# A change to a kernel

A Trainium2 kernel in Tile. Each change is traced through the code before it is run; then its result is given, and at the end why.

## The inputs

From the reference program:

~~~python
D_MODEL = 1024
BATCH = 1
SEQ = 512
DEPTH = 1
CHUNK = 64
Q_BLOCK = 128
N_META = 16
SB_HEADS = 8
SB_HEAD_DIM = 64
GLA_HEADS = 4
GLA_HEAD_DK = 128
GLA_HEAD_DV = 256
GATE_RANK = 16
GATE_TAU = 16.0
D_FF = 2816
CONV_W = 3
N_BRANCHES = 2
EPS = 1e-6
SB_WIDTH = SB_HEADS * SB_HEAD_DIM
GLA_K_WIDTH = GLA_HEADS * GLA_HEAD_DK
GLA_V_WIDTH = GLA_HEADS * GLA_HEAD_DV
IN_WIDTHS = (SB_WIDTH, SB_WIDTH, SB_WIDTH, GLA_K_WIDTH, GLA_K_WIDTH, GLA_V_WIDTH, GLA_V_WIDTH, GATE_RANK, N_BRANCHES * D_MODEL)
IN_TOTAL = 3 * SB_WIDTH + 2 * GLA_K_WIDTH + 2 * GLA_V_WIDTH + GATE_RANK + N_BRANCHES * D_MODEL
kernel_name = "hybrid_stickbreak_gla_convffn_block"
_drawn_inputs = setup_inputs
def setup_inputs(seed: int = 0) -> dict:
    key = jax.random.key(seed)
    ks = jax.random.split(key, 20)
    f32 = jnp.float32
    def nrm(k, shape, scale):
        return jax.random.normal(k, shape, f32) * scale
    def gain(k, n):
        return 1.0 + 0.02 * jax.random.normal(k, (DEPTH, n), f32)
    return {
        "x": nrm(ks[0], (BATCH, SEQ, D_MODEL), 1.0),
        "meta_tokens": nrm(ks[1], (N_META, D_MODEL), 1.0),
        "norm_mix_pre": gain(ks[2], D_MODEL),
        "w_in": nrm(ks[3], (DEPTH, D_MODEL, IN_TOTAL), D_MODEL ** -0.5),
        "w_gk_up": nrm(ks[4], (DEPTH, GATE_RANK, GLA_K_WIDTH), GATE_RANK ** -0.5),
        "b_gk": nrm(ks[5], (DEPTH, GLA_K_WIDTH), 0.1),
        "gla_head_norm": gain(ks[6], GLA_HEAD_DV),
        "w_sb_out": nrm(ks[7], (DEPTH, SB_WIDTH, D_MODEL), SB_WIDTH ** -0.5),
        "w_gla_out": nrm(ks[8], (DEPTH, GLA_V_WIDTH, D_MODEL), GLA_V_WIDTH ** -0.5),
        "w_o": nrm(ks[9], (DEPTH, D_MODEL, D_MODEL), D_MODEL ** -0.5),
        "norm_mix_post": gain(ks[10], D_MODEL),
        "norm_ffn_pre": gain(ks[11], D_MODEL),
        "w_ffn_up": nrm(ks[12], (DEPTH, D_MODEL, D_FF), D_MODEL ** -0.5),
        "w_ffn_gate": nrm(ks[13], (DEPTH, D_MODEL, D_FF), D_MODEL ** -0.5),
        "conv_w": nrm(ks[14], (DEPTH, CONV_W, D_FF), CONV_W ** -0.5),
        "conv_b": nrm(ks[15], (DEPTH, D_FF), 0.02),
        "w_ffn_down": nrm(ks[16], (DEPTH, D_FF, D_MODEL), D_FF ** -0.5),
        "norm_ffn_post": gain(ks[17], D_MODEL),
    }
def setup_inputs(seed=0):
    import zlib
    import numpy as np
    out = dict(_drawn_inputs(seed))
    spreads = {}
    factors = {'gla_head_norm': 4.892,
     'norm_mix_post': 3.547,
     'norm_ffn_pre': 3.407,
     'conv_b': 4.79,
     'norm_ffn_post': 4.973}
    for name, (base, spread) in spreads.items():
        noise = np.random.default_rng([zlib.crc32(name.encode()), seed]).standard_normal(out[name].shape)
        drawn = base * np.exp(spread * noise) if base else spread * noise
        out[name] = __import__('jax').numpy.asarray(drawn.astype(out[name].dtype))
    for name, factor in factors.items():
        out[name] = (out[name] * factor).astype(out[name].dtype)
    return out
~~~

## The kernel

This version passes the check below. Parts that the changes do not touch are left out, as marked.

~~~python
import math
from contextlib import ExitStack
import concourse.bass as bass
import concourse.tile as tile
from concourse import mybir
from concourse.masks import make_identity
from concourse._compat import with_exitstack
F32 = mybir.dt.float32
F32R = mybir.dt.float32r
I32 = mybir.dt.int32
AF = mybir.ActivationFunctionType
ALU = mybir.AluOpType
PSUM = bass.MemoryType.PSUM
P = 128
D = 1024
KT = D // P
NM = 16
SEQ = 512
T = NM + SEQ
SPLIT = 272
T0 = 14
TQ = T - T0
ALL = ((0, SPLIT), (SPLIT, T))
LATE = ((T0, SPLIT), (SPLIT, T))
OUTS = ((0, SPLIT - T0), (SPLIT - T0, TQ))
FFNS = ((0, 256), (256, TQ))
SBH, SBD = 8, 64
GH, GK, GV = 4, 128, 256
RANK = 16
FF = 2816
FT = FF // P
EPS = 1e-6
SET_LN_EXP = 6
C_SBQ, C_SBK, C_SBV = 0, 512, 1024
C_GQ, C_GK, C_GV, C_GR, C_LR = 1536, 2048, 2560, 3584, 4608
C_MSB, C_MGLA = 4624, 5648
CHUNKS = [(0, 128), (128, 128), (256, 128), (384, 128), (512, 16)]
WARM = 6
EASY = 4
EARLY = 3
WIDE, LEVELS = (64, 32), (16, 8, 4, 2, 1)
KB, QB = 32, 16
@with_exitstack
def block_kernel(ctx: ExitStack, tc: tile.TileContext, x, meta_tokens, norm_mix_pre, w_in, w_gk_up, b_gk,
# ... lines 45 to 53 left out
    psm = ctx.enter_context(tc.tile_pool(name="psm", bufs=2, space=PSUM))
    pss = ctx.enter_context(tc.tile_pool(name="pss", bufs=2, space=PSUM))
    cst = ctx.enter_context(tc.tile_pool(name="cst", bufs=1))
    wp = ctx.enter_context(tc.tile_pool(name="wp", bufs=3))
    def mmt(name):
        return psm.tile([P, 1024], F32, tag="mm", name=name)
    def pst(name, tag="s"):
        return pss.tile([P, 512], F32, tag=tag, name=name)
    def f32(ap):
        return ap.bitcast(F32)
    last_raw = [None]
    def load_w(src, nk, name, hi_out=None, lo_out=None, lo_eng=pool, into=None):
        ncol = src.shape[-1]
        raw = wp.tile([P, nk, ncol], F32, tag="raw", name=f"raw_{name}")
        sp.dma_start(raw, src)
        last_raw[0] = raw
        if hi_out is None:
            hi_out = (into or wp).tile([P, nk, ncol], F32R, tag="wh", name=f"wh_{name}", bufs=2)
            lo_out = (into or wp).tile([P, nk, ncol], F32R, tag="wl", name=f"wl_{name}", bufs=2)
        act.copy(hi_out, raw)
        if lo_eng is None:
            return raw, hi_out, lo_out
        lo_eng.tensor_tensor(out=lo_out, in0=raw, in1=f32(hi_out), op=ALU.subtract)
        return hi_out, lo_out
    def cols(w, c0, n=P):
        return w[:, c0 : c0 + n].rearrange("(k p) m -> p k m", p=P)
    def wrows(w, k0, nk, c0, c1):
        return w[k0 * P : (k0 + nk) * P, c0:c1].rearrange("(k p) m -> p k m", p=P)
    last_pr = [None]
    def proj(w, xh, xl, segs, name, apart=False, only=None, pt=None, by_part=False):
        wh, wl = w
        nk, m = wh.shape[1], wh.shape[2]
        (l0, l1), (_, l2) = segs
# ... lines 87 to 93 left out
        for grp in ([[s] for s in segs] if apart else [segs]):
            for n, (k, a, b) in enumerate(steps):
                for dst, lo, hi in grp:
                    last_pr[0] = pe.matmul(dst, a[:, k, :], b[:, k, lo:hi], start=n == 0, stop=n == len(steps) - 1)
        return pt if begins else pt[:m, 512 - l1 + l0 : 512 + l2 - l1]
    last_exp = [None]
    last_r = [None]
    def rstd_of(pl, ss, n, name, between=None, rest=None):
        shp = list(ss.shape)
        r0 = pl.tile(shp, F32, tag=f"rs_r{shp[1]}", name=f"r0_{name}")
        act.activation(r0, ss, AF.Ln, scale=1.0 / n, bias=rest[0] if rest else epst[: shp[0]])
        last_exp[0] = act.activation(r0, r0, AF.Exp, scale=-0.5)
        v = pl.tile(shp, F32, tag=f"rs_v{shp[1]}", name=f"v_{name}")
# ... lines 107 to 109 left out
        a = pl.tile(shp, F32, tag=f"rs_a{shp[1]}", name=f"a_{name}")
# ... lines 111 to 117 left out
    last_low = [None]
    def split(hi, lo, src):
        act.copy(hi, src)
        last_low[0] = dve.tensor_tensor(out=lo, in0=src, in1=f32(hi), op=ALU.subtract)
    def split_v(hi, lo, src):
        dve.tensor_copy(hi, src)
        return dve.tensor_tensor(out=lo, in0=src, in1=f32(hi), op=ALU.subtract)
    def tables(n):
        return act.add_instruction(mybir.InstLoadActFuncSet(
            act_func_set_id=n, name=nc.get_next_instruction_name(), engine=mybir.EngineType.Activation, ins=[], outs=[]))
    def sigmoid(pl, x, m, nm, bufs=1, tag="lse", out=None):
        e = pl.tile(list(x.shape), F32, tag=tag, name=f"lse{nm}", bufs=bufs)
# ... lines 130 to 134 left out
        if m is not None:
            dve.tensor_tensor(out=e, in0=m, in1=e, op=ALU.subtract)
        else:
            dve.scalar_tensor_tensor(out=e, in0=x, scalar=0.0, in1=e, op0=ALU.min, op1=ALU.subtract)
        out = e if out is None else out
        act.activation(out, e, AF.Exp)
        return out
    epst = cst.tile([P, 1], F32, name="epst")
    dve.memset(epst, EPS)
    tables(SET_LN_EXP)
    ident = cst.tile([P, P], F32, name="ident")
    make_identity(nc, ident)
    p00 = ExitStack()
    p0c = p00.enter_context(tc.tile_pool(name="p0c", bufs=1, side="right"))
    tri = cst.tile([P, P], F32R, name="tri")
    neg1 = cst.tile([P, P], F32R, name="neg1")
    ucum = cst.tile([P, P], F32, name="ucum")
    tmpc = p0c.tile([P, P], F32, name="tmpc")
    pool.memset(tmpc, -1.0)
    pool.tensor_copy(neg1, tmpc)
    pool.affine_select(out=tmpc, in_=tmpc, compare_op=ALU.is_ge, fill=0.0, base=0, pattern=[[-1, P]], channel_multiplier=1)
    pool.tensor_copy(tri, tmpc)
    pool.memset(ucum, 1.0 / 16.0)
    pool.affine_select(out=ucum, in_=ucum, compare_op=ALU.is_ge, fill=0.0, base=0, pattern=[[1, P]], channel_multiplier=-1)
    ghT = cst.tile([P, 2], F32, name="ghT")
    cw = cst.tile([P, 4, FT], F32, name="cw")
    p1 = ExitStack()
    ph = p1.enter_context(tc.tile_pool(name="ph", bufs=1))
    hnh = ph.tile([P, KT, T], F32R, name="hnh")
    hnl = ph.tile([P, KT, T], F32R, name="hnl")
    gT = cst.tile([P, KT], F32, name="gT")
    g1T = cst.tile([P, KT], F32, name="g1T")
    g2T = cst.tile([P, KT], F32, name="g2T")
    mT = cst.tile([P, NM - T0, KT], F32, name="mT")
    last_yg = [None]
    last_hi = [None]
    def split_g(pl, hi, lo, src, g, nm, lo_eng=dve):
        y = pl.tile([P, *src.shape[1:]], F32, tag="yg", name=f"yg{nm}", bufs=4)
        last_yg[0] = dve.tensor_tensor(out=y, in0=src, in1=g.unsqueeze(2).broadcast_to(list(src.shape)), op=ALU.mult)
        last_hi[0] = act.copy(hi, y)
        return lo_eng.tensor_tensor(out=lo, in0=y, in1=f32(hi), op=ALU.subtract)
    with tc.tile_pool(name="p0", bufs=2, side="right") as p0:
        xts = {i: p0.tile([P, D], F32, name=f"xt{i}", bufs=1) for i in range(1, 5)}
        xm = p0.tile([P, P], F32, name="xm", bufs=1)
        g8 = p0.tile([KT, P], F32, name="g8", bufs=1)
        for i in (1, 2):
            sp.dma_start(xts[i], x[(i - 1) * P : i * P, :])
        sp.dma_start(g8, norm_mix_pre[0].rearrange("(k p) -> k p", p=P))
        sp.dma_start(xm, meta_tokens.rearrange("t (k p) -> (t k) p", p=P))
        def warm(n, nm):
            tp = pst(f"warm{nm}", "z")
            for _ in range(n):
                pe.matmul(tp[:, :P], ident, ident, start=True, stop=True)
        warm(10, 0)
        tp = pst("g")
        pe.transpose(tp[:, :KT], g8, ident[:KT, :KT])
        act.copy(gT, tp[:, :KT])
        same = p0.tile([P, P], F32, name="same", bufs=1)
        pool.memset(same, 1.0)
        sv = same.rearrange("p (t k) -> p t k", k=KT)
        pool.affine_select(out=sv, in_=sv, compare_op=ALU.is_ge, fill=0.0, base=0, pattern=[[-KT, NM], [0, KT]], channel_multiplier=1)
        sel = pool.affine_select(out=sv, in_=sv, compare_op=ALU.is_ge, fill=0.0, base=KT - 1, pattern=[[KT, NM], [0, KT]], channel_multiplier=-1)
        def stats(i, after=None):
            xt = xts.get(i, xm)
            junk = p0.tile([P, D], F32, tag="junk", name=f"junk{i}", bufs=1)
            ss = p0.tile([P, 1], F32, tag="ss", name=f"ss{i}")
            with tc.issue_after(after.ins) if after else ExitStack():
                act.activation(junk[:, : xt.shape[1]], xt, AF.Square, accum_out=ss)
            if not i:
                tp = pst("ssm")
                pe.matmul(tp[:, :1], same, ss, start=True, stop=True)
                ss = tp[:, :1]
            return rstd_of(p0, ss, D, f"in{i}")
        def scaled(xt, r, eng):
            if eng is act:
                return act.mul(xt, xt, r)
            return eng.tensor_scalar(out=xt, in0=xt, scalar1=r, scalar2=None, op0=ALU.mult)
        def turned(i, r):
            for b in range(2):
                scaled(xts[i][:, 512 * b : 512 * b + 512], r, SC[i][b])
            tps = []
            for b in range(2):
                tps.append(pst(f"tp{i}_{b}", "sz"[i % 2]))
                for k in range(4):
                    c = (4 * b + k) * P
                    with tc.issue_after(last_pr[0].ins) if i > 2 else ExitStack():
                        last_tp[0] = pe.transpose(tps[b][:, k * P : (k + 1) * P], xts[i][:, c : c + P], ident)
            return tps
        def parted(i, b, tp):
            t, ks = slice(NM + (i - 1) * P, NM + i * P), slice(4 * b, 4 * b + 4)
            return split_g(p0, hnh[:, ks, t], hnl[:, ks, t], tp.rearrange("p (k t) -> p k t", k=4), gT[:, ks], f"{i}_{b}", LO[i][b])
        last_tp = [None]
        SC = {1: (dve, dve), 2: (act, dve), 3: (dve, dve), 4: (act, act)}
        LO = {1: (pool, pool), 2: (dve, pool), 3: (dve, pool), 4: (dve, pool)}
        first = {}
        d1 = stats(1)
        d2 = stats(2, last_exp[0])
        t1 = turned(1, d1)
        parted(1, 0, t1[0])
        d0 = stats(0, last_exp[0])
        r0 = last_r[0]
        t2 = turned(2, d2)
        with tc.issue_after(last_exp[0].ins):
            raw, *first["k"] = load_w(cols(w_in, C_GK), KT, "gk0", lo_eng=None)
        xs = scaled(xm, d0, act)
        tp = pst("tpm")
        last_tp[0] = pe.transpose(tp[:, :P], xm, ident)
        with tc.issue_after(xs.ins):
            parted(1, 1, t1[1])
        parted(2, 0, t2[0])
        with tc.issue_after(r0.ins):
            low2 = parted(2, 1, t2[1])
        split_g(p0, hnh[:, :, :NM], hnl[:, :, :NM], tp[:, :P].rearrange("p (t k) -> p k t", k=KT), gT, "m")
        hi2 = last_hi[0]
        with tc.issue_after(last_yg[0].ins):
            dve.tensor_tensor(out=first["k"][1], in0=raw, in1=f32(first["k"][0]), op=ALU.subtract)
        for i in (3, 4):
            sp.dma_start(xts[i], x[(i - 1) * P : i * P, :])
        rlr = cst.tile([P, KT, RANK], F32, name="rlr")
        sp.dma_start(rlr, cols(w_in, C_LR, RANK))
        with tc.issue_after(last_tp[0].ins):
            warm(WARM, 1)
        first["pt"] = proj(first["k"], hnh, hnl, ALL, "gk0", only=[0], by_part=True)
        d3 = stats(3, hi2)
        d4 = stats(4, last_exp[0])
        for i, d in ((3, d3), (4, d4)):
            for b, tp in enumerate(turned(i, d)):
                low4 = parted(i, b, tp)
        cr = p0.tile([FT, 4, P], F32, name="cr", bufs=1)
        sp.dma_start(cr[:, 0:3, :], conv_w.rearrange("r (m p) -> m r p", p=P))
        sp.dma_start(cr[:, 3, :], conv_b[0].rearrange("(m p) -> m p", p=P))
        small = []
        for t, src in ((ghT, gla_head_norm[0]), (g1T, norm_mix_post[0]), (g2T, norm_ffn_pre[0]), (mT, meta_tokens[T0:, :])):
            n = src.shape[0] // P if len(src.shape) == 1 else src.shape[0] * KT
            r = p0.tile([n, P], F32, name=f"small{len(small)}", bufs=1)
            sp.dma_start(r, src.rearrange("(k p) -> k p" if len(src.shape) == 1 else "t (k p) -> (t k) p", p=P))
            small.append((t, r, n))
        with tc.issue_after(last_tp[0].ins):
            tp = pst("cwt")
            for r in range(4):
# ... lines 275 to 285 left out
    p00.close()
    p2 = ExitStack()
    po_ = p2.enter_context(tc.tile_pool(name="po_", bufs=1, side="right"))
    oh = po_.tile([P, 8, TQ], F32R, name="oh")
    ol = po_.tile([P, 8, TQ], F32R, name="ol")
    pst_ = p2.enter_context(tc.tile_pool(name="stg", bufs=1, side="right"))
    def sb_proj(j):
        r = []
        for nm, c0 in (("k", C_SBK), ("q", C_SBQ), ("v", C_SBV)):
            t = pst_.tile([P, T], F32, tag=nm, name=f"raw_{nm}{j}")
            act.copy(t, proj(load_w(cols(w_in, c0 + j * P), KT, f"s{nm}{j}"), hnh, hnl, ALL, f"s{nm}{j}"))
            r.append(t)
        return r
    with ExitStack() as pgs:
        pgc = pgs.enter_context(tc.tile_pool(name="pgc", bufs=1))
        mk = {}
        for h in LEVELS:
            with tc.issue_after(low4.ins) if h < EASY else ExitStack():
                w = pgc.tile([P, 64], F32, tag="mw", name=f"mw{h}", bufs=2)
# ... lines 305 to 310 left out
                m = pgc.tile([P, QB], F32, name=f"mk{h}")
                with tc.issue_after(last_yg[0].ins):
                    dve.tensor_reduce(out=m, in_=w.rearrange("p (r i) -> p i r", i=QB), op=ALU.add, axis=mybir.AxisListType.X)
                mk[h] = m
        mkd = pgc.tile([P, KB], F32, name="mkd")
        with tc.issue_after(last_yg[0].ins):
            dve.tensor_reduce(out=mkd, in_=ident.rearrange("p (r i) -> p i r", i=KB), op=ALU.add, axis=mybir.AxisListType.X)
        G = pgc.tile([P, 5, 512], F32, name="G")
        with tc.tile_pool(name="plr", bufs=2) as plr:
            wst = plr.tile([P, KT, 48], F32R, name="wst", bufs=1)
            pool.memset(f32(wst), 0.0)
            with tc.issue_after(last_exp[0].ins):
                act.copy(wst[:, :, 0:RANK], rlr)
            wst_lo = pool.tensor_tensor(out=wst[:, :, 32 : 32 + RANK], in0=rlr, in1=f32(wst[:, :, 0:RANK]), op=ALU.subtract)
            with tc.issue_after(last_exp[0].ins), tc.issue_after(wst_lo.ins):
                first["q"] = load_w(cols(w_in, C_GQ), KT, "gq0")
            wg = plr.tile([P, 512], F32R, name="wg", bufs=1)
            pool.memset(f32(wg), 0.0)
            rwg = plr.tile([RANK, 512], F32, name="rwg", bufs=1)
            sp.dma_start(rwg, w_gk_up)
            with tc.issue_after(last_yg[0].ins):
                for q in (0, 32, 96):
                    dve.tensor_copy(wg[q : q + RANK, :], rwg)
                dve.tensor_tensor(out=wg[64 : 64 + RANK, :], in0=rwg, in1=f32(wg[0:RANK, :]), op=ALU.subtract)
            bbc = plr.tile([P, 512], F32, name="bbc", bufs=1)
            sp.dma_start(bbc, b_gk[0].partition_broadcast(P))
            gst = plr.tile([P, T], F32R, name="gst", bufs=1)
            pool.memset(f32(gst), 0.0)
            for lo, hi in ALL:
                lr = pst(f"lr{lo}", "z")[:, : hi - lo]
                for k in range(KT):
                    for b, xx in enumerate((hnh, hnl)):
                        last_lr = pe.matmul(lr[:48], wst[:, k, :], xx[:, k, lo:hi], start=k == 0 and b == 0, stop=k == KT - 1 and b == 1)
                if not lo:
                    first["lr"] = last_lr
                act.copy(gst[0:RANK, lo:hi], lr[0:RANK])
                act.copy(gst[64 : 64 + RANK, lo:hi], lr[0:RANK])
                act.copy(gst[96 : 96 + RANK, lo:hi], lr[32 : 32 + RANK])
                dve.tensor_tensor(out=gst[32 : 32 + RANK, lo:hi], in0=lr[0:RANK], in1=f32(gst[0:RANK, lo:hi]), op=ALU.subtract)
            for c, (t, n) in enumerate(CHUNKS):
                pc = pst(f"pg{c}", "sz"[c % 2])
                pe.matmul(pc[:n], gst[:, t : t + n], wg, start=True, stop=True)
                X = plr.tile([P, 512], F32, tag="X", name=f"X{c}", bufs=5)
                dve.tensor_tensor(out=X[:n], in0=pc[:n], in1=bbc[:n], op=ALU.add)
                e = plr.tile([P, 512], F32, tag="e", name=f"e{c}", bufs=5)
                act.activation(e[:n], X[:n], AF.Abs)
                act.activation(e[:n], e[:n], AF.Exp, scale=-1.0)
                act.activation(e[:n], e[:n], AF.Ln, bias=1.0)
                dve.scalar_tensor_tensor(out=G[:n, c, :], in0=X[:n], scalar=0.0, in1=e[:n], op0=ALU.min, op1=ALU.subtract)
        def gla_proj(h):
            r = []
            for nm, c0, sc in (("k", C_GK + h * P, 1.0), ("q", C_GQ + h * P, GK ** -0.5)):
                w = first[nm] if h == 0 else load_w(cols(w_in, c0), KT, f"g{nm}{h}")
                if h == 0 and nm == "k":
                    pt = first["pt"]
                    proj(w, hnh, hnl, ALL, f"g{nm}{h}", only=[1], pt=pt)
                    pt = pt[:, 512 - 272 : 768]
                else:
                    with tc.issue_after(first["lr"].ins) if h == 0 else ExitStack():
                        pt = proj(w, hnh, hnl, ALL, f"g{nm}{h}", apart=h == 0)
                t = pgc.tile([P, T], F32, tag=f"g{nm}", name=f"g{nm}{h}", bufs=2)
                act.mul(t, pt, sc)
                r.append(t)
            vT = pgc.tile([P, 2, T], F32, tag="gv", name=f"gv{h}", bufs=2)
            for u in range(2):
                pt = proj(load_w(cols(w_in, C_GV + (2 * h + u) * P), KT, f"gv{h}_{u}", lo_eng=pool if h or u else dve), hnh, hnl, ALL, f"gv{h}_{u}")
                act.copy(vT[:, u, :], pt)
            return (*r, vT)
        pg = pgs.enter_context(tc.tile_pool(name="pg", bufs=1))
        kts = [pg.tile([P, T], F32, name=f"kt{i}") for i in range(2)]
        for kt in kts:
            pool.memset(kt, 0.0)
        def gla(h, k, q, vT):
# ... lines 384 to 386 left out
            cum = pg.tile([P, T], F32, tag="cum", name=f"cum{h}", bufs=1)
            act.copy(cum, pt[:, :T])
            attT = pg.tile([P, T], F32, tag="attT", name=f"attT{h}", bufs=1)
            pool.memset(attT, 0.0)
            near = pg.tile([P, 5, KB], F32, tag="near", name=f"near{h}", bufs=1)
# ... lines 392 to 400 left out
            def factors(lv, n, kt):
                nb = n // (2 * lv)
                cv = cum[:, :n].rearrange("p (b l) -> p b l", l=2 * lv)
                Dt = pg.tile([P, T], F32, tag="D", name=f"D{h}_{lv}", bufs=2)
                dv = Dt[:, :n].rearrange("p (b l) -> p b l", l=2 * lv)
                dve.tensor_tensor(out=dv, in0=cv, in1=cv[:, :, lv - 1 : lv].broadcast_to([P, nb, 2 * lv]), op=ALU.subtract)
                act.activation(dv[:, :, lv:], dv[:, :, lv:], AF.Exp)
                act.activation(dv[:, :, :lv], dv[:, :, :lv], AF.Exp, scale=-1.0)
                qt = pg.tile([P, 264], F32, tag="qt", name=f"qt{h}_{lv}", bufs=2)
# ... lines 410 to 417 left out
            for lv in WIDE:
                kt = kts[lv == 32]
                qt = factors(lv, 512, kt)
                pl = pst(f"pl{h}_{lv}", "z")
                for b in range(4 * 64 // lv):
                    c, r = divmod(b * lv, 64)
                    pe.matmul(pl[2 * r : 2 * r + lv, c * lv : c * lv + lv], kt[:, 2 * lv * b : 2 * lv * b + lv],
                              qt[:, b * lv : b * lv + lv], start=True, stop=True, skip_group_check=True)
                for r in range(0, 128, 2 * lv):
                    act.copy(av[r : r + lv, :, r + lv : r + 2 * lv], pl[r : r + lv, : 4 * lv].rearrange("p (c t) -> p c t", c=4))
            for i, lv in enumerate(LEVELS):
                n = 512 if lv >= 16 else T
                kt = kts[i % 2]
                qt = factors(lv, n, kt)
                pl = pst(f"pl{h}_{lv}", "z")
                some = blocks if n == T else blocks[:16]
                for c, r, t, kn in some:
                    pe.matmul(pl[r : r + kn, c * QB : c * QB + kn // 2], kt[:, t : t + kn], qt[:, t // 2 : (t + kn) // 2],
                              start=True, stop=True, skip_group_check=True)
                for rows, c, kn in ((P, slice(0, 4), KB), (16, slice(4, 5), 16)):
# ... lines 438 to 441 left out
                    dve.copy_predicated(near[:rows, c, :kn].rearrange("p c (b l) -> p c b l", l=2 * lv)[:, :, :, lv:],
                                        m.unsqueeze(1).broadcast_to([rows, nc_, nb, lv]),
                                        pl[:rows, c.start * QB : c.stop * QB].rearrange("p (c t) -> p c t", t=QB)[:, :, : kn // 2]
                                        .rearrange("p c (b l) -> p c b l", l=lv))
            for r in range(0, P, KB):
                act.copy(av[r : r + KB, :, r : r + KB], near[r : r + KB, 0:4, :])
            act.copy(attT[:16, 512:T], near[:16, 4, :16])
            ah = pg.tile([P, T], F32R, tag="ah", name=f"ah{h}", bufs=1)
            al = pg.tile([P, T], F32R, tag="al", name=f"al{h}", bufs=1)
            split(ah, al, attT)
            vh = pg.tile([P, 5, GV], F32R, tag="vh", name=f"vh{h}", bufs=1)
            vl = pg.tile([P, 5, GV], F32R, tag="vl", name=f"vl{h}", bufs=1)
# ... lines 454 to 462 left out
            eq = pg.tile([P, T], F32, tag="D", name=f"eq{h}", bufs=2)
            act.activation(eq[:, P:], cum[:, P:], AF.Exp)
            dve.tensor_tensor(out=eq[:, P:], in0=eq[:, P:], in1=q[:, P:], op=ALU.mult)
            qh = pg.tile([P, T - P], F32R, tag="qh", name=f"qh{h}", bufs=1)
            ql = pg.tile([P, T - P], F32R, tag="ql", name=f"ql{h}", bufs=1)
            split(qh, ql, eq[:, P:])
            el = pg.tile([P, 4], F32, tag="el", name=f"el{h}", bufs=2)
            cc = cum[:, :512].rearrange("p (c t) -> p c t", c=4)
            act.activation(el.unsqueeze(2), cc[:, :, P - 1 : P], AF.Exp)
            kd = pg.tile([P, T], F32, tag="D", name=f"kd{h}", bufs=2)
            kdv = kd[:, :512].rearrange("p (c t) -> p c t", c=4)
            dve.tensor_tensor(out=kdv, in0=cc, in1=cc[:, :, P - 1 : P].broadcast_to([P, 4, P]), op=ALU.subtract)
            act.activation(kd[:, :512], kd[:, :512], AF.Exp, scale=-1.0)
            dve.tensor_tensor(out=kd[:, :512], in0=kd[:, :512], in1=k[:, :512], op=ALU.mult)
# ... lines 477 to 479 left out
            kh = pg.tile([P, 512], F32R, tag="kh", name=f"kh{h}", bufs=1)
            kl = pg.tile([P, 512], F32R, tag="kl", name=f"kl{h}", bufs=1)
            split(kh, kl, tp)
            ob = pg.tile([P, 5, GV], F32, tag="ob", name=f"ob{h}", bufs=1)
            ss = pg.tile([P, 5], F32, tag="ss", name=f"gss{h}", bufs=2)
            dve.memset(ss, 1.0)
            junk = pg.tile([P, GV], F32, tag="gj", name=f"gj{h}", bufs=1)
            S = None
            for c, (t, n) in enumerate(CHUNKS):
# ... lines 489 to 497 left out
                if c < 4:
# ... lines 499 to 502 left out
                    Sn = pg.tile([P, GV], F32, tag="S", name=f"S{h}_{c}", bufs=2)
# ... lines 504 to 507 left out
                    S = Sn
                    Sh = pg.tile([P, GV], F32R, tag="Sh", name=f"Sh{h}_{c}", bufs=2)
                    Sl = pg.tile([P, GV], F32R, tag="Sl", name=f"Sl{h}_{c}", bufs=2)
# ... lines 511 to 514 left out
            sr = pg.tile([P, 2, TQ], F32, tag="sr", name=f"sr{h}", bufs=2)
            for u in (2 * h, 2 * h + 1):
                pt = proj(load_w(cols(w_in, C_GR + u * P), KT, f"gr{u}"), hnh, hnl, LATE, f"gr{u}")
                v = sr[:, u - 2 * h, :]
                act.copy(v, pt)
                e = sigmoid(pg, v, None, f"r{u}")
                dve.scalar_tensor_tensor(out=v, in0=v, scalar=ghT[:, u - 2 * h : u - 2 * h + 1], in1=e, op0=ALU.mult, op1=ALU.mult)
            for c0, ncs in ((0, 2), (2, 2), (4, 1)):
# ... lines 523 to 527 left out
                t, e = CHUNKS[c0][0], CHUNKS[c0 + ncs - 1][0] + CHUNKS[c0 + ncs - 1][1]
                lo = max(t, T0)
                d = (slice(None), slice(2 * h, 2 * h + 2), slice(lo - T0, e - T0))
                g = pg.tile([P, 2, 256], F32, tag="gated", name=f"gated{h}_{c0}", bufs=1)[:, :, : e - lo]
                dve.tensor_tensor(out=g, in0=tp.rearrange("p (u t) -> p u t", u=2)[:, :, lo - t : e - t], in1=sr[:, :, lo - T0 : e - T0], op=ALU.mult)
                split(oh[d], ol[d], g)
        kqv = gla_proj(0)
# ... lines 535 to 537 left out
    pm = p1.enter_context(tc.tile_pool(name="pm", bufs=1))
    sbh = pm.tile([P, 4, T], F32R, name="sbh")
    sbl = pm.tile([P, 4, T], F32R, name="sbl")
    tg = pm.tile([P, 8, TQ], F32, name="tg")
    with tc.tile_pool(name="pa", bufs=1) as pa:
        last_v = [None]
        def sb_parts(j, k, q, v):
            ks = pa.tile([P, 2, T], F32R, tag="ks", name=f"ks{j}")
            qh = pa.tile([P, 2, T], F32R, tag="qh", name=f"qh{j}")
            ql = pa.tile([P, 2, T], F32R, tag="ql", name=f"ql{j}")
            sc = SBD ** -0.5
            for hd in range(2):
                o, n = slice(64 * hd, 64 * hd + 64), slice(64 - 64 * hd, 128 - 64 * hd)
                act.copy(ks[o, hd, :], k[o])
                with tc.issue_after(last_v[0].ins) if j == 2 else ExitStack():
                    dve.tensor_tensor(out=ks[n, hd, :], in0=k[o], in1=f32(ks[o, hd, :]), op=ALU.subtract)
                act.mul(qh[o, hd, :], q[o], sc)
                dve.scalar_tensor_tensor(out=ql[o, hd, :], in0=q[o], scalar=sc, in1=f32(qh[o, hd, :]), op0=ALU.mult, op1=ALU.subtract)
                act.copy(qh[n, hd, :], f32(qh[o, hd, :]))
                dve.tensor_copy(ql[n, hd, :], f32(ql[o, hd, :]))
            vs = pa.tile([P, 5, 2, P], F32R, tag="vs", name=f"vs{j}")
            for c0, ncs, rows in ((0, 4, P), (4, 1, 16)):
# ... lines 560 to 563 left out
                split(vs[:rows, c0 : c0 + ncs, :, 0:64], vs[:rows, c0 : c0 + ncs, :, 64:128], tv)
            return ks, qh, ql, vs
        def logits(dst, w, hd, ks, qs, st):
            for i in range(2):
                pe.matmul(dst, w[0][:, hd, ks], w[1 + i][:, hd, qs], start=st and i == 0, stop=False, skip_group_check=True)
        def softplus(z, n, rows, nm, i):
            e = pa.tile([P, 512], F32, tag="e", name=f"e{nm}", bufs=2)
            act.activation(e[:rows, :n], z, AF.Abs)
            act.activation(e[:rows, :n], e[:rows, :n], AF.Exp, scale=-1.0)
            act.activation(e[:rows, :n], e[:rows, :n], AF.Ln, bias=1.0)
            v = pa.tile([P, 512], F32, tag="v", name=f"v{nm}", bufs=2)
            dve.scalar_tensor_tensor(out=v[:rows, :n], in0=z, scalar=0.0, in1=e[:rows, :n], op0=ALU.max, op1=ALU.add)
            return v
        def strict(ap, base, pattern):
            pool.affine_select(out=ap, in_=ap, compare_op=ALU.is_ge, fill=0.0, base=base, pattern=pattern, channel_multiplier=-1)
        def parts(src, tag, nm, rows, n, shape, bufs=1):
            hi = pa.tile(shape, F32R, tag=tag + "h", name=f"{tag}h{nm}", bufs=bufs)
            lo = pa.tile(shape, F32R, tag=tag + "l", name=f"{tag}l{nm}", bufs=bufs)
            last_v[0] = split_v(hi[:rows, :n], lo[:rows, :n], src)
            return hi, lo
        def two(dst, lhs, hl, c1):
            for i in range(2):
                pe.matmul(dst, lhs, hl[i][c1], start=False, stop=False, skip_group_check=True)
        def weights(z, rows, n, nm, masks, tag, bufs, later=()):
            w = pa.tile([P, 512], F32, tag="w", name=f"w{nm}", bufs=2)
            act.activation(w[:rows, :n], z, AF.Exp)
            masks(w)
            for c, f in later:
                dve.tensor_tensor(out=w[:rows, c], in0=w[:rows, c], in1=f, op=ALU.mult)
            return parts(w[:rows, :n], tag, nm, rows, n, [P, n], bufs)
        def passed(nm, vp, rows, n, cs, tag):
            s = pst(f"s{nm}")[:, :n]
            for i in range(2):
                pe.matmul(s, neg1[:rows, :], vp[i][:rows, cs], start=i == 0, stop=i == 1)
            e = pa.tile([P, n], F32, tag=f"E{tag}", name=f"E{nm}")
            act.activation(e, s, AF.Exp)
            return e
        def sb(j, ks, qh, ql, vs):
            qk = (ks, qh, ql)
            S = slice
            o32 = pa.tile([P, T], F32, tag="o32", name=f"o32_{j}")
# ... lines 605 to 623 left out
            def mask3(w):
                w = w[:, :288].rearrange("p (h t) -> p h t", h=2)
                strict(w[:, :, :P], -1, [[0, 2], [1, P]])
                dve.tensor_tensor(out=w[:, :, P:], in0=w[:, :, P:], in1=e4, op=ALU.mult)
# ... lines 628 to 634 left out
            def add_halves(hd, src, t0, n):
                lo = pa.tile([64, 512], F32, tag="lo", name=f"lo{j}_{hd}_{t0}")
                act.copy(lo[:, :n], src[64:128])
                dve.tensor_tensor(out=o32[64 * hd : 64 * hd + 64, t0 : t0 + n], in0=src[0:64], in1=lo[:, :n], op=ALU.add)
            for hd in range(2):
                add_halves(hd, pm16[:, 16 * hd : 16 * hd + 16], 0, 16)
            for hd in range(2):
                wts = []
                e = e3[:, hd, :]
                for i in (2, 1, 0):
                    t = max(i * P, NM)
                    n = T - t
                    nm = f"{i}{j}_{hd}"
# ... lines 648 to 661 left out
                po = pst(f"po{j}_{hd}")
                ops = [(t - NM, vs[:, i, hd, :], b) for i, t, wt in reversed(wts) for b in wt]
                ops += [(384 - NM, vs[:, 3, hd, :], b[:, 144 * hd : 144 * hd + 144]) for b in w3]
                ops += [(512 - NM, vs[:16, 4, hd, :], b[:16, 32 * hd + 16 : 32 * hd + 32]) for b in ws]
                ops.append(ops.pop(1))
                for q, (c, a, b) in enumerate(ops):
                    pe.matmul(po[:, c:], a, b, start=q == 0, stop=q == len(ops) - 1, skip_group_check=True)
                add_halves(hd, po, NM, 512)
            split_v(sbh[:, j, :], sbl[:, j, :], o32)
            last_v[0] = low
        def gated_gla(j):
            pt = proj(load_w(cols(w_in, C_MGLA + j * P), KT, f"mg{j}"), hnh, hnl, LATE, f"mg{j}")
            e = sigmoid(pa, pt, tg[:, j, :], f"g{j}")
            pt = proj(load_w(cols(w_gla_out, j * P), 8, f"go{j}"), oh, ol, OUTS, f"go{j}")
            dve.tensor_tensor(out=tg[:, j, :], in0=pt, in1=e, op=ALU.mult)
# ... lines 677 to 683 left out
        p2.close()
        p2 = ExitStack()
        pe_ = p2.enter_context(tc.tile_pool(name="pe_", bufs=1, side="right"))
        gates, mh, ml = {}, {}, {}
        def gate_sb(j):
            gates[j] = pe_.tile([P, TQ], F32, tag=f"mh{j}", name=f"gate{j}")
            m = pe_.tile([P, TQ], F32, tag=f"ml{j}", name=f"min{j}")
            pt = proj(load_w(cols(w_in, C_MSB + j * P), KT, f"ms{j}"), hnh, hnl, LATE, f"ms{j}")
            sigmoid(pe_, pt, m, f"s{j}", 2, out=gates[j])
        for j in range(8):
            gate_sb(j)
    pr = p2.enter_context(tc.tile_pool(name="pr", bufs=1, side="right"))
    woh = pr.tile([P, 8, 512], F32R, name="woh")
    wol = pr.tile([P, 8, 512], F32R, name="wol")
    NT = NM - T0
    m2 = pr.tile([P, 8, NT], F32, name="m2")
    zero = pr.tile([1, P + 512], F32R, name="zero")
    pool.memset(f32(zero), 0.0)
    sel = pr.tile([P, 2, NT], F32, name="sel")
# ... lines 703 to 706 left out
    def meta_products(k0, half, raw):
        for kk in range(2):
            for c in range(2):
                g = 64 * kk + 32 * c
                pe.matmul(meta[g : g + NT, half * 256 : half * 256 + 256], m2[:, k0 + kk, :], raw[:, kk, c * 256 : c * 256 + 256],
                          start=False, stop=False, skip_group_check=True)
    late = None
    for j in range(8):
        e = pr.tile([P, TQ], F32, tag="e", name=f"mix{j}", bufs=2)
# ... lines 716 to 721 left out
        mh[j] = pe_.tile([P, TQ], F32R, tag=f"mh{j}", name=f"mh{j}")
        ml[j] = pe_.tile([P, TQ], F32R, tag=f"ml{j}", name=f"ml{j}")
        split(mh[j], ml[j], e)
        dve.tensor_copy(m2[:, j, :], e[:, : NM - T0])
        if j % 2:
            load_w(wrows(w_o, j - 1, 2, 512, D), 2, f"o{j}", hi_out=woh[:, j - 1 : j + 1, :], lo_out=wol[:, j - 1 : j + 1, :])
            late = j - 1, 1, last_raw[0]
    meta_products(*late)
    p1.close()
    p3 = ExitStack()
    pf = p3.enter_context(tc.tile_pool(name="pf", bufs=1))
    hb = pf.tile([P, 4, D], F32, name="hb")
    dr = ctx.enter_context(tc.tile_pool(name="dr", bufs=1, space=bass.MemoryType.DRAM))
    hbd = dr.tile([4, P, D], F32, name="hbd")
    pn = p3.enter_context(tc.tile_pool(name="pn", bufs=1))
    h2h = pn.tile([P, KT, TQ], F32R, name="h2h")
    h2l = pn.tile([P, KT, TQ], F32R, name="h2l")
    wx = p3.enter_context(tc.tile_pool(name="wx", bufs=1))
    with tc.tile_pool(name="pw", bufs=1) as pw:
        g1bc = pw.tile([P, D], F32, name="g1bc")
        act.dma_start(g1bc, norm_mix_post[0].partition_broadcast(P))
        xr = pw.tile([P, 4, D], F32, name="xr")
        act.dma_start(xr, x.rearrange("(i p) d -> p i d", p=P))
        g2bc = pw.tile([P, D], F32, name="g2bc")
        act.dma_start(g2bc, norm_ffn_pre[0].partition_broadcast(P))
        sq = pw.tile([P, 5, 2], F32, name="sq")
        sq2 = pw.tile([P, 5, 2], F32, name="sq2")
        def gained(i, pt, hf):
            c = slice(hf * 512, hf * 512 + 512)
            pt = pos[(i - 1) // 2][:, (i - 1) % 2 * 512 : (i - 1) % 2 * 512 + 512] if pt is None else pt
            junk = pw.tile([P, 512], F32, tag="junk", name=f"wj{i}_{hf}")
            act.activation(junk, pt, AF.Square, accum_out=sq[:, i, hf : hf + 1])
            dve.tensor_tensor(out=hb[:, i - 1, c], in0=pt, in1=g1bc[:, c], op=ALU.mult)
        def whole(i, sq, nm):
            ss = pw.tile([P, 1], F32, tag="ss", name=f"{nm}{i}", bufs=2)
            dve.tensor_tensor(out=ss, in0=sq[:, i, 0:1], in1=sq[:, i, 1:2], op=ALU.add)
            return rstd_of(pw, ss, D, f"{nm}{i}")
# ... lines 759 to 761 left out
        def normed(i):
            h, xi = hb[:, i - 1, :], xr[:, i - 1, :]
            r = whole(i, sq, "mix")
            for hf in range(2):
                c = slice(hf * 512, hf * 512 + 512)
                dve.scalar_tensor_tensor(out=h[:, c], in0=h[:, c], scalar=r, in1=xi[:, c], op0=ALU.mult, op1=ALU.add)
                junk = pw.tile([P, 512], F32, tag="junk", name=f"wk{i}_{hf}")
                last_wk[0] = act.activation(junk, h[:, c], AF.Square, accum_out=sq2[:, i, hf : hf + 1])
            r = whole(i, sq2, "ffn")
            y = ys[i] = pw.tile([P, D], F32, tag="y", name=f"y{i}", bufs=2)
# ... lines 772 to 774 left out
        def turned(i, b):
            t, y = slice((i - 1) * P, i * P), ys[i]
            tp = pst(f"ht{i}_{b}")
            with tc.issue_after(last_mm[0].ins):
                for k in range(4):
                    c = (4 * b + k) * P
                    last_ht = pe.transpose(tp[:, k * P : (k + 1) * P], y[:, c : c + P], ident)
            ks = slice(4 * b, 4 * b + 4)
            with tc.issue_after(last_wk[0].ins) if i == 3 else ExitStack():
                split(h2h[:, ks, t], h2l[:, ks, t], tp.rearrange("p (k t) -> p k t", k=4))
            last_tr[0] = last_ht
        def mini():
# ... lines 787 to 793 left out
            def rstd(src, nm):
                s = pw.tile([P, KT, nt], F32, tag="msq", name=f"msq{nm}")
                act.activation(s, src, AF.Square)
                tp = pst(f"ms{nm}")
                yield
                pe.matmul(tp[:, : nt * KT], ones, s.rearrange("p k t -> p (k t)"), start=True, stop=True)
                ss = pw.tile([P, nt], F32, tag="mss", name=f"mss{nm}")
                dve.tensor_reduce(out=ss, in_=tp[:, : nt * KT].rearrange("p (k t) -> p t k", t=nt), op=ALU.add, axis=mybir.AxisListType.X)
                return rstd_of(pw, ss, D, nm).unsqueeze(1).broadcast_to([P, KT, nt])
            h = pw.tile([P, KT, nt], F32, name="hm")
# ... lines 804 to 806 left out
            g = pw.tile([P, KT, nt], F32, name="hmg")
# ... lines 808 to 810 left out
            yield
        def gate_half(pt, w, lo, hi, between={}):
            wh, wl = w
            for k in range(KT):
                for q, (a, b) in enumerate(((wh, h2h), (wh, h2l), (wl, h2h))):
                    last_mm[0] = pe.matmul(pt[:, lo:hi], a[:, k, :], b[:, k, lo:hi], start=lo == 0 and k == 0 and q == 0,
                                           stop=k == KT - 1 and q == 2, skip_group_check=True)
                    if 3 * k + q in between:
                        between[3 * k + q]()
        ones = pw.tile([P, P], F32, name="ones")
        pool.memset(ones, 1.0)
        last_mm = [None]
        def second(i, between={}):
            t = (i - 1) * P + NM - T0
            ops = [(m[k][:, t : t + P], w[:, k, :]) for k in range(8) for m, w in ((mh, woh), (mh, wol), (ml, woh))]
            pt = pst(f"wob{i}", "z")
            for q, (a, b) in enumerate(ops):
                last_mm[0] = pe.matmul(pt, a, b, start=q == 0, stop=q == len(ops) - 1)
                if q in between:
                    between[q]()
            return pt
# ... lines 832 to 838 left out
        pos = [mmt("wo12"), mmt("wo34")]
        def first_half(i, ks):
            t = slice(i * P + NM - T0, i * P + P + NM - T0)
            for k in ks:
                a, b = (w[:, k % 2, :] for w in pairs[k // 2])
                for q, (m, w) in enumerate(((mh, a), (mh, b), (ml, a))):
                    last_mm[0] = pe.matmul(pos[i // 2][:, (i % 2) * 512 : (i % 2) * 512 + 512], m[k][:, t], w, start=k == 0 and q == 0, stop=k == 7 and q == 2)
# ... lines 846 to 851 left out
        for i in range(4):
            with tc.issue_after(last_mm[0].ins):
                first_half(i, range(4, 8))
            if i == 0:
# ... lines 856 to 860 left out
        mc = pw.tile([P, 512], F32, name="mc")
# ... lines 862 to 881 left out
    NP, HT = FT // 2, SEQ // 2
    pq = ctx.enter_context(tc.tile_pool(name="pq", bufs=1, side="right"))
    S2, A12, A22, S4, S3 = range(5)
    As = pq.tile([P, 5, NP, HT], F32, name="As")
    A11 = pq.tile([P, 2, NP, HT], F32R, tag="first", name="A11")
    S1 = pq.tile([P, 2, NP, HT], F32R, tag="second", name="S1")
    with tc.tile_pool(name="pu", bufs=2) as pu:
        for m in range(FT):
# ... lines 890 to 893 left out
            if m % 2 == 0:
                yp = pu.tile([P, 3, HT], F32, tag="yp", name=f"yp{m}", bufs=1)
                y = yp[:, 0:2, :].rearrange("p s t -> p (s t)")
                dst = y
            else:
                y = pu.tile([P, SEQ], F32, tag="y", name=f"cy{m}", bufs=1)
# ... lines 900 to 916 left out
            p = m // 2
            dve.tensor_tensor(out=yp[:, 2, :], in0=yp[:, 1, :], in1=As[:, A22, p, :], op=ALU.subtract)
            for o, i in ((A11, 0), (S1, 2)):
                split(o[:, 0, p, :], o[:, 1, p, :], yp[:, i, :])
            dve.tensor_tensor(out=As[:, S3, p, :], in0=yp[:, 0, :], in1=yp[:, 1, :], op=ALU.subtract)
            dve.tensor_tensor(out=As[:, S2, p, :], in0=yp[:, 2, :], in1=yp[:, 0, :], op=ALU.subtract)
            dve.tensor_tensor(out=As[:, S4, p, :], in0=As[:, S2, p, :], in1=As[:, A12, p, :], op=ALU.add)
    with tc.issue_after(last_gelu.ins):
        tables(SET_LN_EXP)
    p3.close()
    with tc.tile_pool(name="pd", bufs=1, reuse_waits="tile") as pd:
        wd = w_down.rearrange("(q s p) m -> s p q m", s=2, p=P)
        HC = D // 2
        CH = [(q, min(2, NP - q)) for q in range(0, NP, 2)]
        p1 = pd.tile([P, 2, HC], F32, name="p1")
        yb = pd.tile([P, 4, D], F32, name="yb")
        g3bc = pd.tile([P, D], F32, name="g3bc")
        junk = pd.tile([P, HC], F32, name="dj")
        ssq = pd.tile([P, 4, 2], F32, name="ssq")
        tw = pd.tile([P, NP, HC], F32, name="tw")
        L, R = slice(0, HC), slice(HC, D)
        def block(s, c, q, nk):
            return wd[s][:, q : q + nk, c]
        def raw_of(s, c, q, nk, nm):
            r = wp.tile([P, nk, HC], F32, tag="raw", name=f"raw_{nm}{q}")
            last_raw[0] = sp.dma_start(r, block(s, c, q, nk))
            return r
        turn = [0]
        def product(nm, operand, source, dsts, first, last, beside=None, apart=False):
            ops, mm = [], [None, None]
            for n, (q, nk) in enumerate(CH):
# ... lines 948 to 950 left out
                wh = pl_.tile([P, nk, HC], F32R, tag="wh", name=f"wh_{nm}{q}", bufs=2)
                wl = pl_.tile([P, nk, HC], F32R, tag="wl", name=f"wl_{nm}{q}", bufs=2)
# ... lines 953 to 962 left out
                for i, k, j, a, b in ops:
                    with tc.issue_after(mm[0].ins) if apart and i and n == len(CH) - 1 else ExitStack():
                        mm[i] = pe.matmul(dsts[i], a, b, start=first and k == 0 and j == 0, stop=last and k == NP - 1 and j == 2, skip_group_check=True)
                ops = []
        def whole(o):
            return lambda q, nk, nm: (o[:, 0, q : q + nk, :], o[:, 1, q : q + nk, :])
        def late_split(o):
            def of(q, nk, nm):
                sh = pd.tile([P, nk, HT], F32R, tag="sh", name=f"sh_{nm}{q}", bufs=3)
                sl = pd.tile([P, nk, HT], F32R, tag="sl", name=f"sl_{nm}{q}", bufs=3)
                split(sh, sl, As[:, o, q : q + nk, :])
                return sh, sl
            return of
        def plain(s, c, nm):
            return lambda q, nk: raw_of(s, c, q, nk, nm)
        def add(c, nm, q, nk):
            r = c(q, nk)
            t = tw[:, q : q + nk, :]
            dve.tensor_tensor(out=t, in0=t, in1=r, op=ALU.add)
            return t
        def kept(t):
            return lambda q, nk: t[:, q : q + nk, :]
        def by_transfer(t, s, c):
            return lambda n, q, nk: pool.dma_start(out=t[:, q : q + nk, :], in_=block(s, c, q, nk), accum_op=ALU.add)
        def halves(t):
            return [t[:, i * HC : i * HC + HC] for i in range(2)]
        def square(i, src, h):
            act.activation(junk, src, AF.Square, accum_out=ssq[:, i, h : h + 1])
        def gain(i, src, c):
            dve.tensor_tensor(out=yb[:, i, c], in0=src, in1=g3bc[:, c], op=ALU.mult)
        def finish(i, c, src):
            rest = []
            for f in (1.0, -0.5):
                rest.append(pd.tile([P, 1], F32, tag=f"s{f}", name=f"s{f}_{i}", bufs=2))
                dve.tensor_scalar(out=rest[-1], in0=ssq[:, i, 1:2], scalar1=f / D, scalar2=f * EPS, op0=ALU.mult, op1=ALU.add)
            r = rstd_of(pd, ssq[:, i, 0:1], D, f"out{i}", lambda: gain(i, src, c), rest)
            for hf in range(2):
                c = slice(hf * HC, hf * HC + HC)
                dve.scalar_tensor_tensor(out=yb[:, i, c], in0=yb[:, i, c], scalar=r, in1=hbr[:, i, c], op0=ALU.mult, op1=ALU.add)
                (sp if hf else act).dma_start(out[i * P : (i + 1) * P, c], yb[:, i, c])
# ... lines 1003 to 1006 left out
        def later(*jobs):
            def of(n, q, nk):
                for job in jobs:
                    job(n, q, nk)
            return of
        def t1(n, q, nk):
            add(plain(0, R, "t1"), "t1", q, nk)
        def t2(shift):
            def of(n, q, nk):
                if 0 <= n + shift < len(CH):
                    add(kept(tv), "t2", *CH[n + shift])
            return of
        def t4(odd):
            def of(n, q, nk):
                if n % 2 == odd:
                    r = raw_of(1, L, q, nk, "t4")
                    with tc.issue_after(last_low[0].ins):
                        add(lambda q, nk: r, "t4", q, nk)
            return of
        qa = [pst("dA0"), pst("dA1", "z")]
        product("p1", whole(A11), lambda q, nk: first.get(q, tw[:, q : q + nk, :]), qa, True, True, t1)
        tv = pq.tile([P, NP, HC], F32, tag="first", name="tv")
# ... lines 1029 to 1032 left out
        qd = halves(mmt("dD"))
        product("p5", whole(S1), kept(tw), qd, True, True, t2(-3))
        for i in range(2):
            act.copy(yb[:, 2 + i, R], qd[i])
        qb = halves(mmt("dB"))
        product("p6", late_split(S2), kept(tw), qb, True, True, t2(3))
        for i in range(2):
            dve.tensor_tensor(out=yb[:, i, R], in0=qb[i], in1=p1[:, i, :], op=ALU.add)
        product("p3", late_split(S4), kept(tv), qd, False, True, later(by_transfer(tv, 0, R), t4(0)))
        hbr = pq.tile([P, 2 * NP * HT], F32, tag="second", name="hbr")[:, : 4 * D].rearrange("p (i d) -> p i d", d=D)
# ... lines 1043 to 1067 left out
_INS = ["x", "meta_tokens", "norm_mix_pre", "w_in", "w_gk_up", "b_gk", "gla_head_norm", "w_sb_out", "w_gla_out", "w_o",
        "norm_mix_post", "norm_ffn_pre", "w_ffn_up", "w_ffn_gate", "conv_w", "conv_b", "w_ffn_down", "norm_ffn_post"]
_OUTS = [((1, SEQ, D), "float32")]
def kernel(**inputs):
# ... lines 1072 to 1077 left out
    for name in _INS:
        a = _np.ascontiguousarray(inputs[name])
        arrays[f"in_{name}_dram"] = a
        args.append(nc.dram_tensor(f"in_{name}_dram", a.shape, mybir.dt.from_np(a.dtype), kind="ExternalInput").ap())
    for i, (shape, dtype) in enumerate(_OUTS):
        args.append(nc.dram_tensor(f"out_{i}_dram", shape, mybir.dt.from_np(_np.dtype(dtype)), kind="ExternalOutput").ap())
# ... lines 1084 to 1088 left out
~~~

## The check

Each version is built for the chip and then run in the instruction-level simulator with its race detector on. The run must end, and the outputs must be finite and agree with the reference within bounds. A version can fail by a data race, a semaphore race, a deadlock, NaN or inf, wrong values, a read of memory that it has not written, or a refusal by the build. The simulator fills memory that was never written with NaN and refuses most reads of bytes that still belong to an earlier tile. Tile gives a tile its slot at its first write; tiles of one tag take their slots in the order in which the code first writes them, while other ready work may be reordered; a deadlock over slots is found when the kernel is built. The race detector takes semaphore waits and drains, with what follows from them, as order. Queue order serves between TensorE's matmuls and transposes, except in the row-tile case below; on another engine it does not order a compute instruction's write after an earlier compute instruction's read, whatever the distance. It also counts as data races, when nothing orders them, two engines on one PSUM bank and 32-partition quadrant, reads included; two matmuls from different row tiles of one tiling mode into one bank and quadrant; and two Pool instructions in which different Q7 cores both read or both write the same 16 partitions, the cores being counted from each operand's start partition. A wait on an engine's compute instruction covers its earlier compute instructions. Most reads of SBUF or PSUM bytes last written under another tensor's name are refused, padding included.

## Change 1, to the kernel above

~~~diff
--- before.py
+++ after.py
@@ -168,11 +168,12 @@
     mT = cst.tile([P, NM - T0, KT], F32, name="mT")
     last_yg = [None]
     last_hi = [None]
-    def split_g(pl, hi, lo, src, g, nm, lo_eng=dve):
+    def split_g(pl, hi, lo, src, g, nm, lo_eng=dve, behind=None):
         y = pl.tile([P, *src.shape[1:]], F32, tag="yg", name=f"yg{nm}", bufs=4)
         last_yg[0] = dve.tensor_tensor(out=y, in0=src, in1=g.unsqueeze(2).broadcast_to(list(src.shape)), op=ALU.mult)
         last_hi[0] = act.copy(hi, y)
-        return lo_eng.tensor_tensor(out=lo, in0=y, in1=f32(hi), op=ALU.subtract)
+        with tc.issue_after(behind.ins) if behind else ExitStack():
+            return lo_eng.tensor_tensor(out=lo, in0=y, in1=f32(hi), op=ALU.subtract)
     with tc.tile_pool(name="p0", bufs=2, side="right") as p0:
         xts = {i: p0.tile([P, D], F32, name=f"xt{i}", bufs=1) for i in range(1, 5)}
         xm = p0.tile([P, P], F32, name="xm", bufs=1)
@@ -220,9 +221,9 @@
                     with tc.issue_after(last_pr[0].ins) if i > 2 else ExitStack():
                         last_tp[0] = pe.transpose(tps[b][:, k * P : (k + 1) * P], xts[i][:, c : c + P], ident)
             return tps
-        def parted(i, b, tp):
+        def parted(i, b, tp, behind=None):
             t, ks = slice(NM + (i - 1) * P, NM + i * P), slice(4 * b, 4 * b + 4)
-            return split_g(p0, hnh[:, ks, t], hnl[:, ks, t], tp.rearrange("p (k t) -> p k t", k=4), gT[:, ks], f"{i}_{b}", LO[i][b])
+            return split_g(p0, hnh[:, ks, t], hnl[:, ks, t], tp.rearrange("p (k t) -> p k t", k=4), gT[:, ks], f"{i}_{b}", LO[i][b], behind)
         last_tp = [None]
         SC = {1: (dve, dve), 2: (act, dve), 3: (dve, dve), 4: (act, act)}
         LO = {1: (pool, pool), 2: (dve, pool), 3: (dve, pool), 4: (dve, pool)}
@@ -237,16 +238,17 @@
         with tc.issue_after(last_exp[0].ins):
             raw, *first["k"] = load_w(cols(w_in, C_GK), KT, "gk0", lo_eng=None)
         xs = scaled(xm, d0, act)
-        tp = pst("tpm")
+        tp = pst("tpm", "z")
         last_tp[0] = pe.transpose(tp[:, :P], xm, ident)
         with tc.issue_after(xs.ins):
             parted(1, 1, t1[1])
-        parted(2, 0, t2[0])
+        split_g(p0, hnh[:, :, :NM], hnl[:, :, :NM], tp[:, :P].rearrange("p (t k) -> p k t", k=KT), gT, "m")
+        ygm = last_yg[0]
+        parted(2, 0, t2[0], ygm)
         with tc.issue_after(r0.ins):
-            low2 = parted(2, 1, t2[1])
-        split_g(p0, hnh[:, :, :NM], hnl[:, :, :NM], tp[:, :P].rearrange("p (t k) -> p k t", k=KT), gT, "m")
+            parted(2, 1, t2[1])
         hi2 = last_hi[0]
-        with tc.issue_after(last_yg[0].ins):
+        with tc.issue_after(ygm.ins):
             dve.tensor_tensor(out=first["k"][1], in0=raw, in1=f32(first["k"][0]), op=ALU.subtract)
         for i in (3, 4):
             sp.dma_start(xts[i], x[(i - 1) * P : i * P, :])
~~~

### Trace

1. The diff, hunk by hunk.
- Hunk 1: `split_g` gains `behind`; the final subtract into `lo` is traced inside `tc.issue_after(behind.ins)` when it is given.
- Hunk 2: `parted` passes `behind` on to `split_g`.
- Hunk 3: PSUM tile `tpm` moves from tag "s" to tag "z" of pool `pss` (bufs=2). The meta `split_g` moves ahead of `parted(2, 0)`. `ygm` names the meta multiply. `parted(2, 0)` gets `behind=ygm`. The name `low2` is dropped. `hi2` now names another copy. The subtract into `first["k"][1]` is issued after `ygm`. Touched: tags "s", "z", "yg" (bufs=4), `hnh`, `hnl`.

2. First-write order of the PSUM tags up to this point. `turned` uses `"sz"[i % 2]`, so i=1 gives "z" and i=2 gives "s".
- Tag "z", old: `warm0`, `tp1_0`, `tp1_1`, `warm1`, the `lr` tiles later, with `tp3_0`, `tp3_1` between.
- Tag "s", old: `g`, `ssm`, `tp2_0`, `tp2_1`, `tpm`, `tp4_0`, `tp4_1`.
- Tag "z", new: `warm0`, `tp1_0`, `tp1_1`, `tpm`, `warm1`, `tp3_0`, `tp3_1`.
- Tag "s", new: `g`, `ssm`, `tp2_0`, `tp2_1`, `tp4_0`, `tp4_1`.
Each tag has two slots of one bank; no tag is added, so the bank total stays 4 for `psm` and 4 for `pss`.

3. Can `tpm` get a "z" slot? When `pe.transpose(tp[:, :P], xm, ident)` writes it, `tp1_0` and `tp1_1` hold the two slots. `tp1_0` has one reader, the multiply in `parted(1, 0, t1[0])`, which writes `yg1_0`, the first tile of tag "yg". That multiply needs `gT`, the transposes of `tp1_0`, and a free "yg" slot, and none of these depends on `tpm`. The slot of `tp1_0` is freed and `tpm` takes it.

4. Why the tag had to move with the reordering. Had `tpm` stayed on "s", it would need `tp2_0` or `tp2_1` released; their readers write `yg2_0` and `yg2_1`, which now come after `ygm` in the first-write order of "yg", and `ygm` reads `tpm`. That is a cycle. With `pst("tpm", "z")` the wait is on `tp1_0`, whose reader precedes `ygm`, so this cycle is not formed.

5. Tag "yg", four slots. New first-write order: `yg1_0`, `yg1_1`, `ygm`, `yg2_0`, `yg2_1`, `yg3_0`, `yg3_1`, `yg4_0`, `yg4_1`. The fifth, `yg2_1`, needs one release; `yg1_0` is released after `act.copy(hi, y)` and the Pool subtract (`LO[1]` is `(pool, pool)`), which depend only on `yg1_0`. `yg3_0` then needs a second release, from `yg1_1`, `ygm` or `yg2_0`, all of which complete without tile 3. Sizes: `yg1_0` is [128, 4, 128] fp32, 2048 bytes per partition; `ygm` is [128, 8, 16], 512 bytes. The maximum is unchanged.

6. Does anything upstream of `ygm` depend on something now queued behind it? `ygm` needs `tpm`, which needs `xs = scaled(xm, d0, act)`, which needs `d0 = stats(0, ...)`, which needs `ssm` on tag "s". `ssm` is second on "s", behind `g` only, and gets a free slot. The tail of `rstd_of` is left out; it is traced before all the moved lines. `yg1_1` precedes `ygm` in tag order and is traced under `tc.issue_after(xs.ins)`; `xs` is on ScalarE, so the edge binds the `act.copy` of `parted(1, 1)`. `xs` needs only `d0` and `xm`. The chain runs from earlier-traced to later-traced instructions throughout.

7. The new `issue_after` edges. `parted(2, 0, t2[0], ygm)` has `LO[2][0] = dve`, so its subtract gets an edge to `ygm`, also on VectorE and traced earlier. That subtract reads `yg2_0`, already written after `ygm` by tag order, so the edge adds no new constraint that could close a loop. The subtract into `first["k"][1]` follows `ygm`; in the old code `last_yg[0]` at that line was the same meta multiply, since the meta `split_g` was the last call. `if behind` is the same truth test on an instruction handle as `if after` in `stats`, and it is None for every other caller.

8. `warm(WARM, 1)` on "z". It is now the fifth tile and finds `tp1_1` and `tpm` in the slots. `tp1_1` is released after the multiply into `yg1_1`, `tpm` after `ygm`; both are reachable by step 6. It is queued after `last_tp[0]`, the `tpm` transpose, as before. It writes `tp[:, :P]` with `start=True` and has no reader. Then `tp3_0` and `tp3_1`, queued after `last_pr[0]`, need both slots: `tpm` is released by `ygm`, which `proj(..., only=[0])` itself needs through `hnh[:, :, :NM]`, and `warm1` is released after its six matmuls. Part of `proj` is left out; its PSUM tile is not touched by the diff. On "s", `tp4_0` and `tp4_1` now wait directly on `tp2_0` and `tp2_1`, whose readers precede them in the trace.

9. PSUM bank safety on slot reuse. The transpose into `tpm` writes the bank that VectorE read as `tp1_0`. The Trainium skill, page "PSUM — Partial Sum Buffer", states that two engines on one bank and quadrant collide even at different addresses. The slot is handed over only at release of `tp1_0`, which depends on all its accessors, so the TensorE write waits on the VectorE read. `tpm` has a single reader, the VectorE multiply, and it reads `tp[:, :P]`, columns 0 to 127 on 128 partitions, exactly what the transpose of the [128, 128] `xm` writes. No bytes of `tp1_0` are read under the new name.

10. Values and names. The meta split writes token columns 0 to 15; `parted(1, b)` writes 16 to 143, `parted(2, b)` 144 to 271. The regions are disjoint and the operands are unchanged, so order does not alter the numbers. `hi2` is now the copy of `parted(2, 1)`; it serves only as `after` in `stats(3, hi2)`, a ScalarE ordering edge to an earlier instruction. That copy needs `yg2_1`, reachable by step 5. `low2` appears in no printed line other than its old assignment; `low4` is the name used later. Later uses of `last_yg[0]` see the value set by `parted(4, 1)`, as before.

11. Weighing. No operand, engine or shape changes, no semaphore is handled by hand, and space is constant. The one real hazard is a slot deadlock between "yg" order and the PSUM tags; the riskiest new access is the transpose into `tpm`, and `pst("tpm", "z")` closes it by making it wait on `tp1_0`, whose reader is first in "yg". Residual risk lies in a use of `low2` in omitted lines and in the scheduler's queue order. The forecast is a pass.

Verdict before the run: it passes the check (chance of passing: 88 in 100).

### Result

The version passed the check.

## Why change 1 passed

A near version deadlocked:

~~~text
DeadlockException: Deadlock detected!
Tile mw4_366 (needed by I-367, InstMemset from kernel.py::307) is waiting for a slot of tag 'mw' of pool 'pgc' (bufs=2); all of that tag's slots are held by mw16_354, mw8_360.
Tile raw_gv0_1_641 (needed by I-642, InstDMACopy from kernel.py::68) is waiting for a slot of tag 'raw' of pool 'wp' (bufs=3); all of that tag's slots are held by raw_gk0_193, raw_gq0_394, raw_gv0_0_585.
Tile tpm_199 (needed by I-200, InstMatmult from kernel.py::242) is waiting for a slot of tag 's' of pool 'pss' (bufs=2); all of that tag's slots are held by tp2_0_183, tp2_1_188.
[cut]
~~~

From that version to this one:

~~~diff
--- before.py
+++ after.py
@@ -239,5 +239,5 @@
             raw, *first["k"] = load_w(cols(w_in, C_GK), KT, "gk0", lo_eng=None)
         xs = scaled(xm, d0, act)
-        tp = pst("tpm")
+        tp = pst("tpm", "z")
         last_tp[0] = pe.transpose(tp[:, :P], xm, ident)
         with tc.issue_after(xs.ins):
~~~

The change moves the meta `split_g` ahead of `parted(2, 0, ...)`, so `ygm` becomes the third tile of tag "yg", before `yg2_0` and `yg2_1`. The deciding rule is Tile's, applied to the code: a slot is given at first write, and tiles of one tag are first written in code order.

The near version kept `tp = pst("tpm")` on tag "s". Its message shows `tpm_199` waiting while both slots (bufs=2) are held by `tp2_0_183` and `tp2_1_188`. Those two are released only by the multiplies in `parted(2, 0)` and `parted(2, 1)`, which write `yg2_0` and `yg2_1`. These follow `ygm`, and `ygm` reads `tpm`, which closes the cycle. The message as printed does not name the "yg" link; it comes from the code. The waits on "mw" and "raw" are likely downstream: the subtract that reads `raw_gk0` and fills `first["k"][1]` is issued after `ygm`, and the `tensor_reduce` that reads the "mw" tiles follows `last_yg[0]`.

`tp = pst("tpm", "z")` keeps it right: `tpm` now waits on `tp1_0`, whose only reader writes `yg1_0`, the first tile of the tag. In the original kernel `pst("tpm")` was safe because the meta split came after both `parted(2, b)` calls, so `tp2_0` was released without `ygm`.

The trace in hindsight. Steps 3 and 4 decided it. Step 4 set out the cycle on tag "s" through `tp2_0`, `tp2_1` and the "yg" order, and the near version's message names that same wait for `tpm_199`. Steps 6 and 8 rested partly on the left-out lines of `rstd_of` and `proj`, and step 10 on the absence of `low2` from the printed lines. The pass settles these doubts for the build and the simulator: no omitted line needs `low2`, and the queue order forms no cycle. A run on the chip: not run.

To carry over. When a change reorders calls that allocate from one tag, list the new first-write order of that tag and of each PSUM tag feeding it. Then check that every tile waiting for a slot waits on a holder whose accessors do not depend on that waiting tile, by data, through those orders or through an `issue_after` edge.
